# Two-layer hybrid attention transformer step on prompt and latent tokens

A Trainium2 kernel in Tile, and a series of changes to it. Each change is traced through the code, then its result is given.

The kernel runs two transformer layers over three token blocks `TB`, two of 512 latent tokens and one of 256 prompt tokens, with the operands of the projection and feed-forward matmuls split into a high and a low part. `Weights` streams raw weights over `sp` into two `wraw` slots and one `wrawx` slot and turns them into units in four `whl` slots. The feed-forward forms seven products per hidden unit for the latent blocks from sums of quadrants, stores their hidden rows to DRAM through `spill`, and reads them back with `load_h` for the down projection. SBUF tags are reused in turn: the x0, x1 and x2 tags hold residuals, then T4, T3 and scratch, then the residuals reloaded by `load_x`. The scheduler orders accesses by tracked dependencies, and the next tile of a one-slot tag waits until every accessor of the earlier one is done.

## The inputs

The reference program's inputs, by name, type and shape:

~~~text
x_prompt: float32 [1, 256, 1024]
x_sample: float32 [1, 1024, 1024]
cache_a_k: float32 [1, 1, 512, 8, 64]
cache_a_v: float32 [1, 1, 512, 8, 64]
cache_c_k: float32 [1, 1, 512, 4, 64]
cache_c_v: float32 [1, 1, 512, 4, 64]
c: float32 [1, 1024]
c_ctx: float32 [1024]
w_mod: float32 [2, 1024, 6144]
b_mod: float32 [2, 6144]
norm_mix: float32 [2, 1024]
norm_ffn: float32 [2, 1024]
w_in_ab: float32 [1, 1024, 2048]
rpb_a: float32 [1, 8, 15, 31]
w_pool: float32 [1, 4, 128, 128]
pool_scale: float32 [1, 512]
w_out_ab: float32 [1, 1024, 1024]
w_in_c: float32 [1, 1024, 1536]
sink_c: float32 [1, 16]
w_out_c: float32 [1, 1024, 1024]
w_gate_up: float32 [2, 1024, 5632]
w_down: float32 [2, 2816, 1024]
norm_final: float32 [1024]
~~~

## The kernel

This version passes the check below. Parts that the changes do not touch are left out, as marked.

~~~python
from contextlib import ExitStack
import numpy as np
import concourse.bass as bass
import concourse.tile as tile
from concourse import mybir
from concourse._compat import with_exitstack
F32 = mybir.dt.float32
F32R = mybir.dt.float32r
BF = mybir.dt.bfloat16
AF = mybir.ActivationFunctionType
OP = mybir.AluOpType
AX = mybir.AxisListType
PSUM = bass.MemoryType.PSUM
DRAM = bass.MemoryType.DRAM
D = 1024
LAT = 1024
PROMPT = 256
TOK = LAT + PROMPT
PAST = 512
KTOK = PAST + TOK
HID = 2816
NHC = HID // 128
AH = 8
CH = 16
CKV = 4
EPS = 1e-6
SHIFT = 48
BIG = 3e38
NEG = -1e30
TB = [(0, 512), (512, 512), (1024, 256)]
COND = [0, 0, 1]
SWAP = [i ^ 16 for i in range(32)]
WINDOWS = (2, 4, 8, 16)
HEADS = [(8 * (c // 4) + c % 4, 8 * (c // 4) + 4 + c % 4) for c in range(8)]
PADL = 8
UW = PADL + LAT + 16 + PROMPT + 8
UPOS = [PADL, PADL + 512, PADL + LAT + 16]
# ... lines 38 to 74 left out
def units(w):
    k, n = w.shape
    return w.reshape(k // 128, 128, n // 128, 128).transpose(2, 1, 0, 3).reshape(n // 128, 128, k)
def lay_out(x):
# ... lines 79 to 96 left out
    o["w_gu"] = np.stack([units(f["w_gate_up"][l]) for l in range(2)], 0)
    wd = f["w_down"].reshape(2, NHC, 128, 8, 128).transpose(0, 2, 3, 1, 4)
    o["w_down"] = np.stack([np.concatenate(
        [wd[l, :, m:m + 4, 0:2].reshape(128, 1024) for m in (0, 4)]
        + [wd[l, :, m:m + 2, q:q + 4].reshape(128, 1024) for q in range(2, NHC, 4) for m in range(0, 8, 2)], 0).reshape(NHC, 128, 1024)
        for l in range(2)], 0)
    o["w_pool"] = f["w_pool"][0].transpose(1, 0, 2)
# ... lines 104 to 111 left out
def hybrid_step(ctx: ExitStack, tc: tile.TileContext, I: dict, O: list):
# ... lines 113 to 116 left out
    consts = ctx.enter_context(tc.tile_pool(name="consts", bufs=1))
    dr = ctx.enter_context(tc.tile_pool(name="dr", bufs=1, space=DRAM))
    rawp = ctx.enter_context(tc.tile_pool(name="raw", bufs=2))
    apool = ctx.enter_context(tc.tile_pool(name="apool", bufs=1))
    def open_pool(name, bufs=1, side=None, space=None):
        es = ExitStack()
        kw = dict(name=name, bufs=bufs, reuse_waits="tile")
        if side:
            kw["side"] = side
        if space is not None:
            kw["space"] = space
        p = es.enter_context(tc.tile_pool(**kw))
        p_close = es.close
        return p, p_close
    padr = ctx.enter_context(tc.tile_pool(name="padr", bufs=1, side="right"))
    padr.tile([128, 16], F32, name="pad")
    consts.tile([128, 8], F32, name="padl")
    ident = consts.tile([128, 128], F32, name="ident")
    sp.dma_start(ident, I["ident"])
    ones = consts.tile([128, 64], F32, name="ones")
    dve.memset(ones, 1.0)
    eps = consts.tile([128, 1], F32, name="eps")
    dve.memset(eps, EPS)
    cond_raw = consts.tile([128, 8, 2], F32, name="cond_raw")
    sp.dma_start(cond_raw, I["cond"])
    nx, close_nx = open_pool("nx", side="right")
    cond = nx.tile([128, 8, 32], F32, name="cond")
# ... lines 144 to 146 left out
    bmod = consts.tile([128, 2, 48], F32, name="bmod")
    sp.dma_start(bmod, I["b_mod"])
    norms = consts.tile([128, 5, 8], F32, name="norms")
    sp.dma_start(norms, I["norms"])
    pscale = consts.tile([128, 4], F32, name="pscale")
    sinkt = consts.tile([128, CH], F32, name="sinkt")
    modv = consts.tile([128, 2, 48, 2], F32, name="modv")
    moda = consts.tile([128, 2, 2, 8, 2], F32, name="moda")
    shd = consts.tile([128, 2, 4], F32, name="shd")
    def slab(ti, j):
        p, n = apool if j == 0 or ti == 0 else bpool, TB[ti][1]
        pad = SHIFT if ti == 2 else 0
        t = p.tile([128, 8 * n + (64 if pad else 0)], F32R, name=f"A{ti}{j}")
        return t[:, pad:pad + 8 * n].rearrange("p (i c n) -> p i c n", i=2, c=4)
    class Acts:
        def __init__(self, ti):
            self.ti, self.t = ti, {}
        def half(self, j):
            if j not in self.t:
                self.t[j] = slab(self.ti, j)
            return self.t[j]
        def part(self, i, k):
            return self.half(k // 4)[:, i, k % 4, :]
    class Background:
        def __init__(self):
            self.q = []
        def add(self, key, f, ready=0):
            self.q.append((key, ready, f))
        def space(self, key, n):
            for _ in range(n):
                self.add(key, lambda: None)
        def step(self, n=1, now=1 << 30):
            for _ in range(n):
                if not self.q or self.q[0][1] > now or self.q.pop(0)[2]():
                    return
        def need(self, key):
            while any(e[0] == key for e in self.q):
                self.q.pop(0)[2]()
        def flush(self):
            while self.q:
                self.q.pop(0)[2]()
    bg = Background()
    class Weights:
        def __init__(self, jobs, on_pool=()):
            self.on_pool, self.p, self.early, self.xraw, self.st = on_pool, None, None, None, None
            self.raws, self.units, self.hl, self.raw = [], [], {}, {}
            self.live = {"r": 0, "x": 0}
            pairs = [i for i, j in enumerate(jobs) if isinstance(j, tuple)]
            for i, j in enumerate(jobs):
                if not isinstance(j, tuple):
                    self.units.append(("u", len(self.raws)))
                    self.raws.append((j, "r"))
                elif i == pairs[0]:
                    r = []
                    for k, ap in enumerate(a for m in pairs for a in jobs[m]):
                        r.append(len(self.raws))
                        self.raws.append((ap, "x" if k % 3 == 2 else "r"))
                    first = [(k, m) for k in ("G", "AB", "U") for m in range(2)]
                    first = [(c, m) for k, m in first for c in k]
                    for k, m in first + [(k, m) for m in range(2, len(pairs)) for k in "GABU"]:
                        self.units.append((k, r[2 * m]))
            self.nl = self.ns = self.pos = 0
            self.load()
        def load(self):
            while self.nl < len(self.raws):
                ap, k = self.raws[self.nl]
                if self.live[k] == {"r": 2, "x": 1}[k] or (k == "x" and self.xraw is None):
                    return
                r = (rawp if k == "r" else self.xraw).tile([128, 1024], F32, name="wraw" if k == "r" else "wrawx")
                sp.dma_start(r, ap)
                self.raw[self.nl] = r
                self.live[k] += 1
                self.nl += 1
        def free(self, r):
            self.raw.pop(r)
            self.live[self.raws[r][1]] -= 1
            self.load()
        def make(self):
            kind, r = self.units[self.ns]
            g = self.raw.get(r)
            if kind in "ABU":
                u = self.raw[r + 1]
            src = g
            if kind == "U":
                src = u
            elif kind == "A":
                src = self.st
                pool.tensor_tensor(src[:, 512:1024], u[:, 0:512], u[:, 512:1024], op=OP.add)
                pool.tensor_tensor(src[:, 0:512], g[:, 0:512], src[:, 512:1024], op=OP.subtract)
            elif kind == "B":
                pool.tensor_tensor(g[:, 0:512], g[:, 0:512], u[:, 0:512], op=OP.subtract)
                pool.tensor_tensor(g[:, 512:1024], g[:, 512:1024], self.st[:, 0:512], op=OP.add)
            if self.ns == 0 and self.early is not None:
                h = self.early.tile([128, 2, 1024], F32R, name="whl0")
            else:
                h = self.p.tile([128, 2, 1024], F32R, name="whl", bufs=4)
            act.activation(h[:, 0], src, AF.Copy)
            eng = pool if self.ns in self.on_pool else dve
            eng.tensor_tensor(h[:, 1], src, h[:, 0].bitcast(F32), op=OP.subtract)
            self.hl[self.ns] = h
            self.ns += 1
            if kind in ("u", "B"):
                self.free(r)
            elif kind == "U":
                self.free(r + 1)
        def split(self, upto):
            while self.ns <= min(upto, len(self.units) - 1):
                self.make()
        def take(self, n):
            i = self.pos
            self.pos += n
            self.split(i + n - 1)
            return [(j, self.hl.pop(j)) for j in range(i, i + n)]
        def done(self, i):
            self.split(i + 4)
    def dense_k(ps, w, A, ti, k):
        n = TB[ti][1]
# ... lines 264 to 268 left out
    def dense(ps, w, A, ti):
        for k in range(8):
            dense_k(ps, w, A, ti, k)
    def mod_load(p, l, j, k, n, bufs):
        t = p.tile([128, n, 512], F32, name="wmod", bufs=bufs)
        sp.dma_start(t, I["w_mod"][l, j, k:k + n].rearrange("k p c -> p k c"))
        return t
# ... lines 276 to 283 left out
    def mod_now(l, j, ts):
# ... lines 285 to 289 left out
        s = npool.tile([128, 512], F32, name="s2", bufs=3)
# ... lines 291 to 294 left out
        v = npool.tile([128, 32], F32, name="mv", bufs=2)[:, 0:8].rearrange("p (b x) -> p b x", x=2)
# ... lines 296 to 298 left out
        def __init__(self, t):
            self.t, self.i = t, 0
        def tile(self, *_, **__):
            self.i ^= 1
            return self.t[:, 512 * self.i:512 * self.i + 512].rearrange("p (a n) -> p a n", a=1)
    class Mod:
        def __init__(self, p, jobs, bufs, sums=None):
            self.p, self.bufs, self.sums = p, bufs, sums
            self.tiles = [(l, j, k) for l, j in jobs for k in range(8)]
            self.loaded, self.pos, self.nl = {}, 0, 0
            self.pending = []
            self.load(bufs)
        def load(self, upto):
            while self.nl < min(upto, len(self.tiles)):
                self.loaded[self.nl] = mod_load(self.p, *self.tiles[self.nl], 1, self.bufs)
                self.nl += 1
        def step(self):
            if self.pending:
                f = self.pending.pop(0)
                if f:
                    f()
                return True
            if self.pos >= len(self.tiles):
                return False
            l, j, k = self.tiles[self.pos]
            t = self.loaded.pop(self.pos)[:, 0]
            if k == 0:
                self.acc = [(self.sums or npool).tile([128, 512], F32, name="nacc", bufs=2) for _ in range(2)]
            for c, a in enumerate(self.acc):
                if k == 0:
                    dve.tensor_scalar(a, t, cond_raw[:, k, c:c + 1], 0.0, op0=OP.mult, op1=OP.add)
                else:
                    dve.scalar_tensor_tensor(a, t, cond_raw[:, k, c:c + 1], a, op0=OP.mult, op1=OP.add)
            self.pos += 1
            self.load(self.pos + self.bufs)
            if k == 7:
                acc, v = self.acc, npool.tile([128, 32], F32, name="mv", bufs=2)[:, 0:8].rearrange("p (b x) -> p b x", x=2)
                self.pending = [None, None, lambda: self.sum(acc[0], v, 0), lambda: self.sum(acc[1], v, 1),
                                lambda: mod_done(l, j, v)]
            return True
# ... lines 339 to 343 left out
        def all(self):
            while self.step():
                pass
    def mvec(l, six, k, c):
        return modv[:, l, 8 * six + k, c:c + 1]
    class Norm:
        def __init__(self, n):
            self.n = n
            self.acc = None
        def feed(self, xc, eng=pool):
            n = self.n
            if self.acc is None:
                self.acc = npool.tile([128, 512], F32, name="nacc", bufs=2)
                act.activation(self.acc[:, :n], xc, AF.Square)
            else:
                s = npool.tile([128, 512], F32, name="s2", bufs=3)
                act.activation(s[:, :n], xc, AF.Square)
                eng.tensor_tensor(self.acc[:, :n], self.acc[:, :n], s[:, :n], op=OP.add)
        def finish_a(self):
# ... lines 363 to 366 left out
            r = self.r = npool.tile([128, 32], F32, name="nr", bufs=2)
# ... lines 368 to 370 left out
        def finish_b(self):
            self.rstd = ps_tile()
            for b in range(self.n // 128):
                pe.transpose(self.rstd[:, 128 * b:128 * b + 128], self.r[:, 4 + b:5 + b].to_broadcast([128, 128]), ident)
    def norm_tasks(nm, x_of, l, k, ti, A, space=(0, 0)):
# ... lines 376 to 378 left out
        def apply(c):
            if c < 8:
                t[c] = npool.tile([128, 512], F32, name="s2", bufs=3)
# ... lines 382 to 387 left out
        def alloc():
            A[ti] = Acts(ti)
            return nm.finish_a()
# ... lines 391 to 396 left out
    def new_x(p, ti):
        if ti < 2:
            return [p.tile([128, 512], F32, name=f"x{ti}_{c}") for c in range(8)]
        t = [p.tile([128, 4, 256], F32, name=f"x2_{i}") for i in range(2)]
        return [t[c // 4][:, c % 4, :] for c in range(8)]
    def norm_parts(nm, x, l, ti, A, g2):
        n, c_ = TB[ti][1], COND[ti]
        xc = lambda c: x[ti][c]
        def scaled(c):
            dve.scalar_tensor_tensor(xc(c), xc(c), moda[:, l, 1, c, c_:c_ + 1], nm.rstd[:, :n], op0=OP.mult, op1=OP.mult)
        def high(c):
            act.activation(A[ti].part(0, c), xc(c), AF.Identity, bias=mvec(l, 3, c, c_))
        def low(c):
            dve.scalar_tensor_tensor(A[ti].part(1, c), xc(c), mvec(l, 3, c, c_), A[ti].part(0, c).bitcast(F32),
                                     op0=OP.add, op1=OP.subtract)
# ... lines 412 to 417 left out
        def two(hi, lo, src, eng=pool):
            act.activation(hi, src, AF.Copy)
            eng.tensor_tensor(lo, src, hi.bitcast(F32), op=OP.subtract)
        def alloc():
            A[ti] = Acts(ti)
            return nm.finish_a()
# ... lines 424 to 428 left out
        def temp(in0, scalar, in1, op0, op1):
            t = npool.tile([128, 512], F32, name="s2", bufs=3)
            dve.scalar_tensor_tensor(t, in0, scalar, in1, op0=op0, op1=op1)
            return t
        def instead(b, c):
            return [xp.tile([128, 512], F32R, name=f"x{b}_{k}") for k in (c, c + 4)]
        def q22(c):
            scaled(c + 4)
            high(c + 4)
            low(c + 4)
        def first(c):
            scaled(c)
            dve.tensor_tensor(x[0][c], xc(c), x[0][c], op=OP.subtract)
            two(A[1].half(0)[:, 0, c], A[1].half(0)[:, 1, c], x[0][c])
        def second(c):
            dve.scalar_tensor_tensor(x[0][c], x[0][c], mvec(l, 3, c + 4, 0), xc(c + 4), op0=OP.subtract, op1=OP.subtract)
            two(ts[:, 0, c], ts[:, 1, c], x[0][c], pool if c % 2 else dve)
        def third(c):
            t = temp(xc(c + 4), shd[:, l, c:c + 1], xc(c), OP.add, OP.subtract)
            t3[c] = instead(1, c)
            two(*t3[c], t)
        def fourth(c):
            t = temp(x[0][c + 4], mvec(l, 3, c + 4, 0), x[0][c], OP.add, OP.add)
            t4[c] = instead(0, c)
            two(*t4[c], t, pool if c % 2 else dve)
# ... lines 454 to 456 left out
        def __init__(self, n, segs, vs, out, nb=1, bias=None, sink=None):
            self.n, self.segs, self.vs, self.out, self.nb = n, segs, vs, out, nb
            self.bias, self.sink = bias, sink
    class Order:
        def __init__(self, lag, **slots):
            self.lag = lag
            self.free = {k: [0] * n for k, n in slots.items()}
            self.t = {e: 0 for e in (pe, act, dve, pool)}
            self.wait, self.ready = [], []
        def add(self, prio, on, emit, after=(), take=(), give=()):
            s = {"prio": prio, "on": on, "emit": emit, "after": list(after), "take": take, "give": give, "end": None}
            self.wait.append(s)
            return s
        def run(self):
            lag = self.lag
            while self.wait or self.ready:
                for s in [s for s in self.wait if all(d["end"] is not None for d in s["after"])]:
                    self.wait.remove(s)
                    self.ready.append(s)
# ... lines 476 to 497 left out
    def interleave(long, short):
        return long[:8] + short + long[8:]
    def attention(p, us, NP, NT, NR, NB, lag, early, spare, bias_ns, lead):
        psS, c1 = attn_psum
        NU = len(us)
        S, P, M, T, B, PO = {}, {}, {}, {}, {}, {}
        def scores(a):
            bg.need(a)
            for u in (a, a + 1):
                S[u] = psS.tile([128, 1024], F32, name="ps_s", bufs=2)
# ... lines 508 to 512 left out
        def least(u):
            g, n, s = us[u], us[u].n, S[u]
            m = M[u] = p.tile([128, 8], F32, name="sm", bufs=8)
# ... lines 516 to 522 left out
            P[u] = p.tile([128, 896], F32, name="sP", bufs=NP)
            dve.tensor_tensor_reduce(out=P[u][:, 0:n], in0=S.pop(u)[:, 0:n], in1=B.pop(u), scale=1.0,
                                     scalar=BIG if g.sink is None else g.sink(), op0=OP.add, op1=OP.min, accum_out=mn)
        def exps(u):
# ... lines 527 to 531 left out
            if g.bias is None:
                P[u] = p.tile([128, 896], F32, name="sP", bufs=NP)
# ... lines 534 to 549 left out
        def transposes(u, lo, hi):
            nb = us[u].nb
            if lo == 0:
                T[u] = (p.tile([128, 896], F32, name="sT", bufs=NT) if nb == 1 else
                        p.tile([128, 512], F32, name="sR", bufs=NR))
            pt = T[u, lo] = psS.tile([128, 512], F32, name="ps_t", bufs=2)
# ... lines 556 to 564 left out
        def values(a, b, j0, j1, last):
            if j0 == 0:
                PO[a] = psS.tile([128, 512], F32, name="ps_o", bufs=2)
# ... lines 568 to 578 left out
        def in_turn(on, emit, after, take=(), give=()):
            r = tail[0] = o.add((0, 0), {pe: on}, emit, list(after) + ([tail[0]] if tail[0] else []), take, give)
            return r
# ... lines 582 to 629 left out
    def hi_lo(hi, lo, src):
        act.activation(hi, src, AF.Copy)
        dve.tensor_tensor(lo, src, hi.bitcast(F32), op=OP.subtract)
    def split_out(p, dst, src, scale=1.0):
        n = dst.shape[-1]
        t = p.tile([128, 2, 512], F32R, name="stg", bufs=4 if p is st_pool else 3)
        hi, lo = t[:, 0, 0:n], t[:, 1, 0:n]
        act.activation(hi, src, AF.Copy, scale=scale)
        if isinstance(scale, float) and scale == 1.0:
            dve.tensor_tensor(lo, src, hi.bitcast(F32), op=OP.subtract)
        else:
            dve.scalar_tensor_tensor(lo, src, scale, hi.bitcast(F32), op0=OP.mult, op1=OP.subtract)
        sp.dma_start(dst, t[:, :, 0:n].bitcast(F32))
    class Slots:
        def __init__(self, shape, names):
            self.shape, self.names, self.pools, self.i = shape, names, {}, 0
        def add(self, pool, *names):
            for n in names:
                self.pools[n] = pool
        def tile(self):
            n = self.names[self.i % len(self.names)]
            self.i += 1
            return self.pools[n].tile(self.shape, F32R, name=n, bufs=1)
    def parts_in(slots, src):
        t = slots.tile()
        sp.dma_start(t.bitcast(F32), src)
        return t
    def part(t, h, a, n):
        return lambda i: t[64 * h:64 * h + 64, i, a:a + n]
    GROUPS = [2, 4, 4, 4, 4, 4]
    def ff_jobs(l):
        gu = I["w_gu"][l]
        return [(gu[i], gu[NHC + i]) for i in range(NHC)] + [I["w_down"][l, i] for i in range(NHC)]
    def out_proj(W, x, l, A, md, xr, ready):
        nms = [Norm(n) for _, n in TB]
# ... lines 665 to 667 left out
        for g in range(2):
            ws = W.take(4)
            for ti, (o, n) in enumerate(TB):
                for j, (wi, w) in enumerate(ws):
# ... lines 672 to 680 left out
                    if ti == 2:
                        W.done(wi)
                    if md is not None and g == 0:
                        md.step()
                        md.step()
                    bg.step((5, 5, 4 if j else 1)[ti])
                if g == 1:
                    if ti == 0:
# ... lines 689 to 691 left out
                        bg.q += t
                    else:
                        q = bg.q
                        bg.q = t[:1] + q[:1] + t[1:2] + q[1:2]
                        q, t = q[2:], t[2:]
                        while q or t:
                            bg.q += t[:2] + q[:1]
                            q, t = q[1:], t[2:]
        return A2, g2
    def ffn(W, l, x, A, g2, tail, md, xr):
        gq, xp, t2, t3, t4 = g2
        hd = [[dr.tile([128, 2, c, n], F32, name=f"hd{l}_{q}_{ti}") for ti, (_, n) in enumerate(TB)]
              for q, c in enumerate(GROUPS)]
        half = lambda t: lambda i, c: t[:, i, c]
        quad = {"Q11": half(A[0].half(0)), "Q21": half(A[0].half(1)), "Q22": half(A[1].half(1)), "T1": half(A[1].half(0)),
                "T2": half(t2), "T3": lambda i, c: t3[c][i], "T4": lambda i, c: t4[c][i]}
        H, now = {}, [0]
        def mstep():
            if md is not None and now[0] > 1:
                md.step()
        def prod(w, off, name):
            pt = ps_tile()
            t = quad[name]
            for c in range(4):
                wh, wl = w[:, 0, off + 128 * c:off + 128 * c + 128], w[:, 1, off + 128 * c:off + 128 * c + 128]
                pe.matmul(pt, wh, t(0, c), start=(c == 0), stop=False)
                pe.matmul(pt, wh, t(1, c), start=False, stop=False)
                pe.matmul(pt, wl, t(0, c), start=False, stop=(c == 3))
            return pt
        def place(i, ti):
            return hd[(i + 2) // 4][ti][:, :, i if i < 2 else (i + 2) % 4, :]
        def spill(i, ti, src):
            h = xp.tile([128, 2, 512], F32R, name="x2_1")
            hi_lo(h[:, 0], h[:, 1], src)
            sp.dma_start(place(i, ti), h.bitcast(F32))
        def load_h(q, ti):
            t = slab(ti, q % 2) if ti == 2 else slab(q % 2, ti)
            n = GROUPS[q]
            sp.dma_start(t[:, :, 0:n, :].bitcast(F32), hd[q][ti])
            H[q, ti] = t
        def load_x(ti):
            x[ti] = new_x(xp, ti)
            for c in range(8):
                sp.dma_start(x[ti][c], xr[ti][:, c, :])
        def front(i, s):
            now[0] = i
            s["G"] = W.take(1)[0]
            w = s["G"][1]
            bg.need((0, 7))
            m = prod(w, 0, "Q11")
            a = s["a"] = gq.tile([128, 512], F32, name="ea", bufs=2)
            act.activation(a, m, AF.Copy)
            bg.step(6 if i else 2)
            mstep()
            m = prod(w, 512, "Q21")
            c = s["c"] = gq.tile([128, 512], F32, name="ec", bufs=2)
            dve.tensor_tensor(c, a, m, op=OP.add)
            act.activation(c, c, AF.Silu)
            bg.step(6)
        def prompt_gate(i, s):
            wi, w = s["G"]
            pg = ps_tile()
            dense(pg, w, A, 2)
            sg = s["sg"] = (npool.tile([128, 512], F32, name="nacc", bufs=2) if i < 2 else
                            npool.tile([128, 512], F32, name="s2", bufs=3))
            act.activation(sg[:, 0:256], pg[:, 0:256], AF.Silu)
            W.done(wi)
            bg.step(2)
        def up_prompt(i, s, w):
            pu, sg = ps_tile(), s["sg"]
            dense(pu, w, A, 2)
            dve.tensor_tensor(sg[:, 0:256], sg[:, 0:256], pu[:, 0:256], op=OP.mult)
            h = gq.tile([128, 2, 256], F32R, name="ph", bufs=1)
            hi_lo(h[:, 0], h[:, 1], sg[:, 0:256])
            sp.dma_start(place(i, 2), h.bitcast(F32))
        def c21(i, s, w, v):
            m = prod(w, 512, "T4")
            dve.tensor_tensor(v, v, m, op=OP.add)
            dve.tensor_tensor(s["c"], s["c"], v, op=OP.mult)
            spill(i, 0, s["c"])
        def c12(i, a, z):
            act.activation(a, a, AF.Silu)
            dve.tensor_tensor(a, a, z, op=OP.mult)
            spill(i, 1, a)
        def begin():
            for i in range(2):
                front(i, S[i])
            for i in range(2):
                prompt_gate(i, S[i])
            ws = W.take(4)
            wa, wb = ws[0::2], ws[1::2]
            W.st = xp.tile([128, 1024], F32, name="x2_0")
            bg.need("Q22")
            m3 = [prod(wb[0][1], 512, "Q22")]
            bg.need("T1")
            m5 = [prod(wa[i][1], 512, "T1") for i in range(2)]
            bg.need("T2")
            for i in range(2):
                m = prod(wa[i][1], 0, "T2")
                dve.tensor_tensor(S[i]["a"], S[i]["a"], m, op=OP.add)
                if i == 0:
                    W.done(wa[0][0])
            bg.need("T4")
            for i in range(2):
                a = S[i]["a"]
                if i == 1:
                    m3.append(prod(wb[1][1], 512, "Q22"))
                m = prod(wb[i][1], 0, "T3")
                v, z = (npool.tile([128, 512], F32, name="s2", bufs=3) for _ in range(2))
                dve.tensor_tensor(v, a, m, op=OP.add)
                W.done(wb[i][0])
                if i == 0:
                    W.done(wa[1][0])
                dve.tensor_tensor(a, a, m5[i], op=OP.add)
                dve.tensor_tensor(z, v, m5[i], op=OP.add)
                dve.tensor_tensor(a, a, m3[i], op=OP.add)
                c12(i, a, z)
                wi, w = W.take(1)[0]
                up_prompt(i, S[i], w)
                c21(i, S[i], w, v)
                W.done(wi)
        def back(i, s):
            last = i == NHC - 1
            a, c = s["a"], s["c"]
            wi, w = W.take(1)[0]
            m = prod(w, 0, "T2")
            dve.tensor_tensor(a, a, m, op=OP.add)
            mstep()
            m = prod(w, 512, "T1")
            z = npool.tile([128, 512], F32, name="s2", bufs=3)
            act.activation(z, m, AF.Copy)
            W.done(wi)
            mstep()
            (wi, w), (ui, uw) = W.take(2 if last else 1) + ([] if last else [(None, None)])
            if last:
                up_prompt(i, s, uw)
                load_h(0, 2)
            m = prod(w, 0, "T3")
            v = npool.tile([128, 512], F32, name="s2", bufs=3)
            dve.tensor_tensor(v, a, m, op=OP.add)
            pool.tensor_tensor(a, a, z, op=OP.add)
            pool.tensor_tensor(z, v, z, op=OP.add)
            mstep()
            if last:
                load_x(1)
            m = prod(w, 512, "Q22")
            dve.tensor_tensor(a, a, m, op=OP.add)
            c12(i, a, z)
            W.done(wi)
            mstep()
            if not last:
                ui, uw = W.take(1)[0]
                up_prompt(i, s, uw)
            c21(i, s, uw, v)
            W.done(ui)
            mstep()
        def down(q):
            n = 8 // GROUPS[q]
            if q < NQ - 1:
                for m in range(0, 8, n):
                    wi, w = W.take(1)[0]
                    for k in range(n):
                        for ti in range(3):
                            mix(q, m + k, ti, w, 128 * GROUPS[q] * k, None)
                    W.done(wi)
                return
            ws = W.take(4)
            for ti in range(3):
                nm = Norm(TB[ti][1])
                for m in range(8):
                    mix(q, m, ti, ws[m // 2][1], 512 * (m % 2), nm)
                    bg.step(2)
                    if ti == 2 and m % 2:
                        W.done(ws[m // 2][0])
                tail(ti, nm)
        def mix(q, m, ti, w, off, nm):
            n, t, nk = TB[ti][1], H[q, ti], GROUPS[q]
            pt = ps_tile()
            for k in range(nk):
                wh, wl = w[:, 0, off + 128 * k:off + 128 * k + 128], w[:, 1, off + 128 * k:off + 128 * k + 128]
                pe.matmul(pt[:, :n], wh, t[:, 0, k], start=(k == 0), stop=False)
                pe.matmul(pt[:, :n], wh, t[:, 1, k], start=False, stop=False)
                pe.matmul(pt[:, :n], wl, t[:, 0, k], start=False, stop=(k == nk - 1))
            xc = x[ti][m]
            dve.scalar_tensor_tensor(xc, pt[:, :n], mvec(l, 5, m, COND[ti]), xc, op0=OP.mult, op1=OP.add)
            if nm is not None:
                nm.feed(xc)
            elif ti == 0:
                mstep()
        NQ = len(GROUPS)
        S = [{} for _ in range(NHC)]
        begin()
        if md is not None:
            md = Mod(Halves(wp.tile([128, 1024], F32, name="st")), md, 2)
        for i in range(2, NHC):
            front(i, S[i])
            if i == NHC - 1:
                load_h(0, 0)
                load_h(0, 1)
            prompt_gate(i, S[i])
            back(i, S[i])
        load_x(0)
        load_x(2)
        for ti in range(3):
            load_h(1, ti)
        for q in range(NQ):
            down(q)
            if q == NQ - 2 and md is not None:
                md.all()
            if q + 2 < NQ:
                for ti in range(3):
                    load_h(q + 2, ti)
    def psum_dense(name):
        ps, close = open_pool(name, space=PSUM)
        return lambda: ps.tile([128, 512], F32, name="psd", bufs=8), close
# ... lines 907 to 912 left out
    xin = [nx.tile([128, 8, n], F32, name=f"xin{ti}") for ti, (_, n) in enumerate(TB)]
    wp, close_wp = open_pool("w0")
    m0, close_m0 = open_pool("m0")
    for c in range(0, 8, 2):
        sp.dma_start(xin[0][:, c:c + 2, :], I["xt"][:, c:c + 2, 0:512])
    wm = {2: [mod_load(m0, 0, 2, k, 4, 4) for k in (0, 4)]}
    W = Weights([I["w_in_ab"][col[k] + i] for k, i in order0])
    W.p = wp
    wm[0] = [mod_load(m0, 0, 0, k, 4, 4) for k in (0, 4)]
    x0 = Norm(512)
# ... lines 923 to 928 left out
    A = [Acts(0), None, None]
    def apply0(c):
        t = npool.tile([128, 512], F32, name="s2", bufs=3)
# ... lines 932 to 959 left out
    close_m0()
    st_pool, close_st = open_pool("st0")
    qd = [dr.tile([128, 2, TOK], F32, name=f"qd{i}") for i in range(4)]
    kd = [dr.tile([128, 2, KTOK], F32, name=f"kd{i}") for i in range(4)]
    vd = [dr.tile([128, 18, 128], F32, name=f"vd{i}") for i in range(4)]
    yd = dr.tile([128, 2, 4, TOK], F32, name="yd")
    uy = None
    md = Mod(st_pool, [(0, j) for j in range(4, 10)], 4)
    for ti in (1, 2):
        nm = Norm(TB[ti][1])
        for c in range(8):
            bg.add((ti, 0), lambda c=c, nm=nm, ti=ti: nm.feed(xin[ti][:, c, :], dve))
        norm_tasks(nm, lambda c, ti=ti: xin[ti][:, c, :], 0, 0, ti, A)
    def v_out(hp, ti, vg, blocks):
        for b in range(0, len(blocks), 4):
            v = up.tile([128, 4, 128], F32, name="vst", bufs=2)
# ... lines 976 to 986 left out
    def in_out(kind, i, pt, ti):
# ... lines 988 to 991 left out
        if kind in "kv" and ti == 2:
            t = st_pool.tile([128, PROMPT], F32, name="pst", bufs=2)
            act.activation(t, pt[:, :n], AF.Copy)
            sp.dma_start((ak_out if kind == "k" else av_out)[128 * i:128 * i + 128, :], t)
        if kind == "k":
            split_out(st_pool, kd[i][:, :, PAST + o:PAST + o + n], pt[:, :n])
        elif kind == "q":
            if ti < 2:
                t = npool.tile([128, 512], F32, name="s2", bufs=3)
                act.activation(t.rearrange("p (c a b) -> p c a b", c=4, a=8),
                               pt.rearrange("p (a c b) -> p c a b", a=8, c=4)[:, :, ::-1, ::-1], AF.Copy, scale=-0.125)
                split_out(st_pool, qd[i][:, :, o:o + n], t)
            else:
                split_out(st_pool, qd[i][:, :, o:o + n], pt[:, :n], -0.125)
        elif ti == 2:
            bg.add("v", lambda: v_out(i, 2, None, [t[:, 0:128], t[:, 128:256]]))
        else:
            vg = up.tile([128, 4, 256], F32, name="vg", bufs=2)
# ... lines 1010 to 1014 left out
    def ctx_keys(hp):
        t = npool.tile([128, PAST], F32, name="s2", bufs=3)
        sp.dma_start(t, I["kca"][128 * hp:128 * hp + 128, :])
        split_out(st_pool, kd[hp][:, :, 0:PAST], t)
    def pool_mix(g):
        w = WINDOWS[g]
        cur, cl = uy[:, g], (0, UW)
        s = 1
        while s < w:
            d = up.tile([128, UW], F32, name="us", bufs=2)
# ... lines 1025 to 1029 left out
        t = up.tile([128, 2, 2, 8], F32, name="ue", bufs=2)
# ... lines 1031 to 1046 left out
    def load_g(hp):
        gt = prep[hp]["G"] = (p if hp % 2 else ra).tile([128, 16, 2, 48], F32, name="G", bufs=1)
# ... lines 1049 to 1053 left out
    def load_k(hp):
        prep[hp]["K"] = parts_in(kslots, kd[hp])
    def load_q(hp):
        prep[hp]["Q"] = parts_in(qslots, qd[hp])
    side = []
    pos = 0
    for gi, size in enumerate((4, 2, 2, 2, 2, 2, 2)):
# ... lines 1061 to 1089 left out
        if gi == 0:
            close_nx()
            yp, close_yp = open_pool("yp", side="right")
            uy = yp.tile([128, 4, UW], F32, name="uy")
            up, close_up = open_pool("upool", side="right")
            wpool = up.tile([128, 4, 128], F32, name="wpool")
            sp.dma_start(wpool, I["w_pool"])
            sp.dma_start(pscale, I["pool_scale"])
            cntt = up.tile([128, 4, 2, 8], F32, name="cntt")
# ... lines 1099 to 1128 left out
    W = Weights([I["w_out_ab"][u] for u in range(8)] + ff_jobs(0) + [I["w_in_c"][col[k] + i] for k, i in order1],
                (118, 119, 120, 121))
    A = [Acts(ti) for ti in range(3)]
# ... lines 1132 to 1140 left out
    maskb = p.tile([128, 6, 384], BF, name="maskb")
    pool.dma_start(maskb, I["mask_a"].rearrange("p (a b) -> p a b", a=6))
    gbs = [p.tile([128, 896], F32, name=f"gb{i}") for i in range(3)]
    for b in gbs:
        pool.memset(b[:, 0:PAST], 0.0)
    def load_v(hp, name):
        n, bufs, label = {"c": (4, 2, "Vc"), "p": (2, 2, "Vp")}.get(name, (4, 3, "V"))
        v = prep[hp]["V"][name] = p.tile([128, n, 128], F32, name=label, bufs=bufs)
# ... lines 1149 to 1178 left out
    def mix_b(ti):
        o, n = TB[ti]
        for i in range(2):
            pool.dma_start(A[ti].half(1)[:, i], yd[:, i, :, o:o + n])
    def bias_tile(hp, rh, cb, h):
# ... lines 1184 to 1187 left out
        b = gbs[0]
        gbs.append(gbs.pop(0))
        pool.tensor_tensor(b[:, PAST:].rearrange("p (r c) -> p r c", c=32),
                           maskb[:, 3 * rh + ct, :].rearrange("p (r c) -> p r c", c=32),
# ... lines 1192 to 1194 left out
    for hp in range(4):
        us_p = []
        us_l = []
        for cb in range(4):
            for rh in range(2):
                for h in range(2):
                    def segs(h=h, hp=hp, rh=rh, cb=cb):
                        K = prep[hp]["K"]
                        q = part(prep[hp]["Q"], h, 512 * rh + 128 * cb, 128)
                        cs = (0, 8, 24, 32)[cb]
                        def near(i):
                            k = K[64 * h:64 * h + 64, i, PAST:PAST + LAT].rearrange("p (r c) -> p r c", c=64)
                            return k[:, 4 * rh:4 * rh + 12, cs:cs + 32]
                        return [(0, PAST, q, part(K, h, 0, PAST)), (PAST, 384, q, near)]
                    def vs(h=h, hp=hp, rh=rh, cb=cb):
                        V = prep[hp]["V"]
                        r = [V["c"][:, i, 64 * h:64 * h + 64] for i in range(4)]
                        return r + [V[cb][:, rh + t, 64 * h:64 * h + 64] for t in range(3)]
                    def out(k, po, hp=hp, rh=rh, cb=cb):
# ... lines 1214 to 1216 left out
                        mix_out(k, d, v)
                    us_l.append(Unit(896, segs, vs, out, bias=lambda h=h, hp=hp, rh=rh, cb=cb: bias_tile(hp, rh, cb, h)))
        for h in range(2):
            def segs(h=h, hp=hp):
                return [(PROMPT * b, PROMPT, part(prep[hp]["Q"], h, LAT + 128 * b, 128),
                         part(prep[hp]["K"], h, PAST + LAT, PROMPT)) for b in range(2)]
            def vs(h=h, hp=hp):
                return [prep[hp]["V"]["p"][:, i, 64 * h:64 * h + 64] for i in range(2)]
            def out(k, po, hp=hp):
                mix_out(k, [A[2].part(i, hp) for i in range(2)], po[:, 0:PROMPT])
            us_p.append(Unit(2 * PROMPT, segs, vs, out, nb=2))
        us += interleave(us_l, us_p)
    attention(p, us, 4, 4, 2, 3, 80, 3, 1000, 950, 100)
# ... lines 1230 to 1235 left out
    npool, close_np = open_pool("np1")
    wp, close_wp = open_pool("w1")
    W.p = wp
    mix_b(1)
    mix_b(2)
    mp, close_m = open_pool("md", side="right")
    md = Mod(mp, [(0, 10), (0, 11)], 3, mp)
    def gu_pool(W, xp, closes):
        def ready():
            for f in closes:
                f()
            gq, close = open_pool("gq", side="right")
            W.xraw = gq
            W.st = wp.tile([128, 1024], F32, name="st")
            W.load()
            closers.append(close)
            return gq, xp, gq.tile([128, 2, 4, 512], F32R, name="T2"), {}, {}
        return ready
    closers = []
    xr = [dr.tile([128, 8, n], F32, name=f"xr0_{ti}") for ti, (_, n) in enumerate(TB)]
    A, g2 = out_proj(W, xt, 0, A, md, xr, gu_pool(W, nxt["xp"], [md.all, close_m, nxt["w"]]))
    md = [(1, j) for j in range(12)]
    xs = [dr.tile([128, 8, n], F32, name=f"xs_{ti}") for ti, (_, n) in enumerate(TB)]
    A1 = [None] * 3
    def tail0(ti, nm):
        for c in range(8):
            sp.dma_start(xs[ti][:, c, :], xt[ti][c])
        norm_tasks(nm, lambda c: xt[ti][c], 1, 0, ti, A1, (1, 1))
    ffn(W, 0, xt, A, g2, tail0, md, xr)
    closers.pop()()
    A = A1
    p, close_p = open_pool("in1")
    rope = p.tile([128, 2, LAT], F32, name="rope")
    sp.dma_start(rope, I["rope"].rearrange("p (a b) -> p a b", a=2))
    qd1 = [dr.tile([128, 2, TOK], F32, name=f"qe{i}") for i in range(8)]
    kd1 = [dr.tile([128, 2, KTOK], F32, name=f"ke{i}") for i in range(2)]
    vd1 = [dr.tile([128, 10, 128], F32, name=f"ve{i}") for i in range(2)]
    def v_out1(i, ti, t):
# ... lines 1274 to 1278 left out
        v = p.tile([128, 4, 128], F32, name="vst", bufs=1)
        act.activation(v[:, 0:m, :].rearrange("p a b -> p (a b)"), pt[:, 0:n], AF.Copy)
        sp.dma_start(vd1[i][:, o // 128:o // 128 + m, :], v[:, 0:m, :])
    def in_out1(kind, i, pt, ti):
        o, n = TB[ti]
        sc = -0.125 if kind == "q" else 1.0
        dst = qd1[i][:, :, o:o + n] if kind == "q" else kd1[i][:, :, PAST + o:PAST + o + n]
        if kind == "q" and ti == 2:
            split_out(p, dst, pt[:, :n], sc)
            return
        t = p.tile([128, 512], F32, name="rt", bufs=2)
# ... lines 1290 to 1292 left out
        if kind == "v":
            side.append(lambda: v_out1(i, ti, t))
            return
        if ti < 2:
            r = npool.tile([128, 512], F32, name="s2", bufs=3)
# ... lines 1298 to 1302 left out
    def ctx_keys1(i):
        t = p.tile([128, PAST], F32, name="rt", bufs=2)
        sp.dma_start(t, I["kcc"][128 * i:128 * i + 128, :])
        split_out(p, kd1[i][:, :, 0:PAST], t)
# ... lines 1307 to 1310 left out
    def load_k1(j):
        prep1[j]["K"] = parts_in(kslots, kd1[j])
    def load_q1(c):
        QS1[c] = parts_in(qslots, qd1[c])
    pos = 0
    for gi, size in enumerate((4, 2, 2, 2, 2)):
# ... lines 1317 to 1333 left out
        if gi == 3:
# ... lines 1335 to 1338 left out
            maskc = ra.tile([128, 2 * PAST + 640], BF, name="maskc")
# ... lines 1340 to 1350 left out
    W = Weights([I["w_out_c"][u] for u in range(8)] + ff_jobs(1))
    A = [Acts(ti) for ti in range(3)]
# ... lines 1353 to 1356 left out
    def load_v1(j):
        V = prep1[j]["V"] = p.tile([128, 14, 128], F32, name="V1", bufs=2)
        sp.dma_start(V[:, 10:14, :], I["vcc"][:, :, 128 * j:128 * j + 128])
        sp.dma_start(V[:, 0:10, :], vd1[j])
    us = []
    for c in range(8):
# ... lines 1363 to 1371 left out
        for i in range(8):
# ... lines 1373 to 1375 left out
            for h in range(2):
                def segs(st=st, h=h, c=c, i=i, b0=b0, nl=nl):
                    q = part(QS1[c], h, 128 * i, 128)
                    return [(0, PAST, q, part(st["K"], h, 0, PAST)), (PAST, nl, q, part(st["K"], h, PAST + 128 * b0, nl))]
                def vs(st=st, h=h, b0=b0, b1=b1):
                    return [st["V"][:, t, 64 * h:64 * h + 64] for t in [10, 11, 12, 13] + list(range(b0, b1))]
                def out(k, po, c=c, i=i):
                    o = 128 * (i % 4)
                    mix_out(k, [A[i // 4].part(m, c)[:, o:o + 128] for m in range(2)], po[:, 0:128])
                us_l.append(Unit(PAST + nl, segs, vs, out, bias=lambda m0=m0, nl=nl: maskc[:, m0:m0 + PAST + nl],
                                 sink=lambda h=h, c=c: sinkt[:, 2 * c + h:2 * c + h + 1]))
        for h in range(2):
            def segs(st=st, h=h, c=c):
                return [(PROMPT * b, PROMPT, part(QS1[c], h, LAT + 128 * b, 128), part(st["K"], h, PAST + LAT, PROMPT))
                        for b in range(2)]
            def vs(st=st, h=h):
                return [st["V"][:, t, 64 * h:64 * h + 64] for t in (8, 9)]
            def out(k, po, c=c):
                mix_out(k, [A[2].part(m, c) for m in range(2)], po[:, 0:PROMPT])
# ... lines 1395 to 1410 left out
    xr = [dr.tile([128, 8, n], F32, name=f"xr1_{ti}") for ti, (_, n) in enumerate(TB)]
# ... lines 1412 to 1432 left out
_INS = ["x_prompt", "x_sample", "cache_a_k", "cache_a_v", "cache_c_k", "cache_c_v", "c", "c_ctx", "w_mod", "b_mod",
        "norm_mix", "norm_ffn", "w_in_ab", "rpb_a", "w_pool", "pool_scale", "w_out_ab", "w_in_c", "sink_c", "w_out_c",
        "w_gate_up", "w_down", "norm_final"]
_OUTS = [(128, 8, TOK), (512, PROMPT), (512, PROMPT), (256, PROMPT), (256, PROMPT)]
def kernel(**inputs):
# ... lines 1438 to 1444 left out
    for name, a in laid.items():
        arrays[f"in_{name}_dram"] = a
        I[name] = nc.dram_tensor(f"in_{name}_dram", a.shape, _mybir.dt.from_np(a.dtype), kind="ExternalInput").ap()
    for i, shape in enumerate(_OUTS):
        O.append(nc.dram_tensor(f"out_{i}_dram", shape, _mybir.dt.float32, kind="ExternalOutput").ap())
# ... lines 1450 to 1458 left out
~~~

## The check

Each version is built for the chip and then run in the instruction-level simulator with its race detector on. The run must end, and the outputs must be finite and agree with the reference within bounds. A version can fail by a data race (a PSUM bank conflict among them), a semaphore race, a deadlock, NaN or inf, wrong values, a read of memory that it has not written, or a refusal by the build. The simulator fills memory that was never written with NaN and refuses most reads of bytes that still belong to an earlier tile. Tile gives a tile its slot at its first write; tiles of one tag take their slots in the order in which the code first writes them, while other ready work may be reordered; a deadlock over slots is found when the kernel is built.

## Change 1, to the kernel above

~~~diff
--- before.py
+++ after.py
@@ -747,7 +747,7 @@
             c = s["c"] = gq.tile([128, 512], F32, name="ec", bufs=2)
             dve.tensor_tensor(c, a, m, op=OP.add)
             act.activation(c, c, AF.Silu)
-            bg.step(6)
+            bg.step(5)
         def prompt_gate(i, s):
             wi, w = s["G"]
             pg = ps_tile()
@@ -776,8 +776,10 @@
         def begin():
             for i in range(2):
                 front(i, S[i])
+                W.split(10 + i)
             for i in range(2):
                 prompt_gate(i, S[i])
+                bg.step(3)
             ws = W.take(4)
             wa, wb = ws[0::2], ws[1::2]
             W.st = xp.tile([128, 1024], F32, name="x2_0")
@@ -834,6 +836,9 @@
             mstep()
             if last:
                 load_x(1)
+            if last:
+                c21(i, s, uw, v)
+                load_x(0)
             m = prod(w, 512, "Q22")
             dve.tensor_tensor(a, a, m, op=OP.add)
             c12(i, a, z)
~~~

The change calls c21 and load_x(0) after load_x(1) in the last back(), ahead of the existing c21 call, adds W.split(10 + i) and bg.step(3) in begin(), and shortens a bg.step in front(). Two things are to be checked: whether c21 runs exactly once per hidden unit, before load_x(0) takes T4's x0 slots, and whether units made by W.split find W.st live and whl slots free.

The new block under `if last:` calls `c21(i, s, uw, v)` and then `load_x(0)`. The older `c21(i, s, uw, v)` still stands after the `if not last:` block at function level, so units 2 to 20 run it once and unit 21 runs it twice. `c21` works in place: `v` gains the T4 product m, `s["c"]` is multiplied by `v`, and `spill(i, 0, s["c"])` stores it.

With u = v + m, the first call stores c·u. The second adds m again and stores c·u·(u + m) into the same `place(21, 0)`. T4's x0 slots are released only after the second product, so m is the same both times. Since (21 + 2) // 4 is 5, `load_h(5, 0)` fetches this row.

For `W.split`, `W.done(wi)` in `out_proj` with `wi` 4 to 7 already ran `split(8)` to `split(11)`, so `ns` is 12. Both new calls make no unit and touch neither `W.st` nor a `whl` slot.

`down(5)` therefore adds a wrong hidden row to every chunk of `x[0]`, and the latent output is wrong.

Verdict: it gives wrong values.

Result: the version gave wrong values.

~~~text
output 0 (1, 256, 1024): relative error 2.153e-06 (under 2e-2 is asked for); farthest at (0, 194, 474): -0.33208587765693665 for -0.3320543169975281
output 1 (1, 1024, 1024): relative error 3.456e-01 (under 2e-2 is asked for); farthest at (0, 463, 272): -2.0499207973480225 for 4.677474498748779
output 2 (1, 1, 256, 8, 64): relative error 2.084e-06 (under 2e-2 is asked for); farthest at (0, 0, 4, 1, 42): -3.6307179927825928 for -3.630746603012085
output 3 (1, 1, 256, 8, 64): relative error 2.053e-06 (under 2e-2 is asked for); farthest at (0, 0, 69, 3, 40): -4.081358432769775 for -4.081387042999268
output 4 (1, 1, 256, 4, 64): relative error 2.006e-06 (under 2e-2 is asked for); farthest at (0, 0, 178, 2, 35): 0.67946457862854 for 0.6794479489326477
[cut]
~~~

## Change 2, to the kernel above

~~~diff
--- before.py
+++ after.py
@@ -888,10 +888,9 @@
             if i == NHC - 1:
                 load_h(0, 0)
                 load_h(0, 1)
+                load_x(2)
             prompt_gate(i, S[i])
             back(i, S[i])
-        load_x(0)
-        load_x(2)
         for ti in range(3):
             load_h(1, ti)
         for q in range(NQ):
@@ -964,7 +963,7 @@
     vd = [dr.tile([128, 18, 128], F32, name=f"vd{i}") for i in range(4)]
     yd = dr.tile([128, 2, 4, TOK], F32, name="yd")
     uy = None
-    md = Mod(st_pool, [(0, j) for j in range(4, 10)], 4)
+    md = Mod(st_pool, [(0, j) for j in range(4, 8)], 4)
     for ti in (1, 2):
         nm = Norm(TB[ti][1])
         for c in range(8):
@@ -1239,7 +1238,7 @@
     mix_b(1)
     mix_b(2)
     mp, close_m = open_pool("md", side="right")
-    md = Mod(mp, [(0, 10), (0, 11)], 3, mp)
+    md = Mod(mp, [(0, 8), (0, 9)], 3, mp)
     def gu_pool(W, xp, closes):
         def ready():
             for f in closes:
~~~

The change moves load_x(2) ahead of the last prompt_gate, drops the load_x(0) call after the loop, and shortens the layer-0 Mod job lists to j 4–7 and 8–9. Two things are to be checked: whether each x[ti] that mix updates is reloaded into slots that spill and W.st no longer need, and whether every modv column read through mvec(0, 5, ...) is written.

`mix` updates `x[ti][m]`. `load_x` now runs only for 1 and 2, so `x[0]` keeps the tiles it had on entry to `ffn`. `fourth(c)` reads them and then asks for new x0 tiles through `instead(0, c)`. No `bufs=` is passed and `open_pool` defaults to one slot. The old x0_0 is now last used by `mix(5, 0, 0)` and `tail`.

The circle closes: T4's x0_0 waits for the old x0_0, that tile waits for `down()`, `down()` waits for the rows `c21` spills, and `c21` multiplies T4. With the products stopped, units are no longer consumed and both `wraw` slots stay taken.

`load_x(2)` holds a second circle: its x2_1 stands before unit 21's spills, yet lives until `mix` in `down(5)`, which needs them. T4 belongs to `begin()`, so it is met first.

For `modv`, twelve jobs cover 48 columns, four each. `mvec(0, 5, ...)` reads columns 40 to 47, while jobs 10 and 11 are in neither list. Those columns stay unwritten, but the build stops before any run.

Verdict: it deadlocks.

Result: the version deadlocked.

~~~text
DeadlockException: Deadlock detected!
Tile wraw_6337 (needed by I-6338, InstDMACopy from kernel.py::216) is waiting for a slot of tag 'wraw' (without tag= or offset=, a tile's tag is its name) of pool 'raw' (bufs=2); all of that tag's slots are held by wraw_5520, wraw_6032.
Tile x0_0_6193 (needed by I-6195, InstActivation from kernel.py::419) is waiting for a slot of tag 'x0_0' (without tag= or offset=, a tile's tag is its name) of pool 'x0' (bufs=1); all of that tag's slots are held by x0_0_4626.
If the tiles on a line above must be live at the same time, raise bufs= for their tag or give some of them another tag.
  line 1449, in kernel: with _tile.TileContext(nc) as tc:
~~~

## Change 3, to the kernel above

~~~diff
--- before.py
+++ after.py
@@ -780,9 +780,8 @@
                 prompt_gate(i, S[i])
             ws = W.take(4)
             wa, wb = ws[0::2], ws[1::2]
-            W.st = xp.tile([128, 1024], F32, name="x2_0")
             bg.need("Q22")
-            m3 = [prod(wb[0][1], 512, "Q22")]
+            m3 = [prod(wb[i][1], 512, "Q22") for i in range(2)]
             bg.need("T1")
             m5 = [prod(wa[i][1], 512, "T1") for i in range(2)]
             bg.need("T2")
@@ -794,8 +793,6 @@
             bg.need("T4")
             for i in range(2):
                 a = S[i]["a"]
-                if i == 1:
-                    m3.append(prod(wb[1][1], 512, "Q22"))
                 m = prod(wb[i][1], 0, "T3")
                 v, z = (npool.tile([128, 512], F32, name="s2", bufs=3) for _ in range(2))
                 dve.tensor_tensor(v, a, m, op=OP.add)
@@ -882,7 +879,7 @@
         S = [{} for _ in range(NHC)]
         begin()
         if md is not None:
-            md = Mod(Halves(wp.tile([128, 1024], F32, name="st")), md, 2)
+            md = Mod(Halves(xp.tile([128, 1024], F32, name="x2_0")), md, 2)
         for i in range(2, NHC):
             front(i, S[i])
             if i == NHC - 1:
~~~

The change leaves W.st on the wp tile st, issues both Q22 products together in begin(), and places the Halves of Mod in the xp tile x2_0. Two things are to be checked: whether the last Mod access to x2_0 comes before load_x(2) first writes its own x2_0, and whether the psd slots suffice while both m3 and both m5 products are held.

`Halves` hands out two halves of one tile, so its x2_0 is held until `Mod` reads its last block. Twelve jobs of 8 blocks plus 5 `pending` entries make 156 steps. Units 2 to 21 call `mstep()` six times each, so 120 steps precede `load_x(2)`: 75 blocks read, 77 loaded. The other 19 loads come from `mstep()` in `mix`, behind `load_x(2)` in the code, on a tag with one slot.

`load_x(2)` waits on `sp` for x2_0. `tc.manual_schedule()` keeps the written order on `sp`, so the 19 `mod_load` transfers stay behind it. `mix(0, 0, 2)` cannot update `x[2][0]`, and the order that `tc.manual_schedule()` keeps on VectorE holds later drains and `Mod` reads behind that update. Undrained products fill all eight psd slots, and the four `whl` units are not given back. `Mod` never reaches its last block, so x2_0 is never released.

In `begin()` psd does suffice: `m3` and `m5` hold four of eight, and each other product is drained by the next line of `act` or `dve`. The build deadlocks in `down()`.

Verdict: it deadlocks.

Result: the version deadlocked.

~~~text
DeadlockException: Deadlock detected!
Tile whl_11033 (needed by I-11034, InstActivation from kernel.py::243) is waiting for a slot of tag 'whl' (without tag= or offset=, a tile's tag is its name) of pool 'w1' (bufs=4); all of that tag's slots are held by whl_10721, whl_10761, whl_10858, whl_10885.
Tile x2_0_10909 (needed by I-10911, InstDMACopy from kernel.py::735) is waiting for a slot of tag 'x2_0' (without tag= or offset=, a tile's tag is its name) of pool 'x0' (bufs=1); all of that tag's slots are held by x2_0_6636.
Tile psd_11017 (needed by I-11018, InstMatmult from kernel.py::869) is waiting for a slot of tag 'psd' (without tag= or offset=, a tile's tag is its name) of pool 'ps1' (bufs=8); all of that tag's slots are held by psd_10944, psd_10952, psd_10963, psd_10971, psd_10979, psd_10990, psd_10998, psd_11006.
[cut]
~~~

## Change 4, to the kernel above

~~~diff
--- before.py
+++ after.py
@@ -782,7 +782,7 @@
             wa, wb = ws[0::2], ws[1::2]
             W.st = xp.tile([128, 1024], F32, name="x2_0")
             bg.need("Q22")
-            m3 = [prod(wb[0][1], 512, "Q22")]
+            m3 = [prod(wb[i][1], 512, "Q22") for i in range(2)]
             bg.need("T1")
             m5 = [prod(wa[i][1], 512, "T1") for i in range(2)]
             bg.need("T2")
@@ -794,8 +794,6 @@
             bg.need("T4")
             for i in range(2):
                 a = S[i]["a"]
-                if i == 1:
-                    m3.append(prod(wb[1][1], 512, "Q22"))
                 m = prod(wb[i][1], 0, "T3")
                 v, z = (npool.tile([128, 512], F32, name="s2", bufs=3) for _ in range(2))
                 dve.tensor_tensor(v, a, m, op=OP.add)
@@ -882,7 +880,7 @@
         S = [{} for _ in range(NHC)]
         begin()
         if md is not None:
-            md = Mod(Halves(wp.tile([128, 1024], F32, name="st")), md, 2)
+            md = Mod(Halves(xp.tile([128, 1024], F32, name="x2_0")), md, 2)
         for i in range(2, NHC):
             front(i, S[i])
             if i == NHC - 1:
~~~

The change issues both Q22 products together in begin() and moves the Halves of Mod from the wp tile st to an xp tile named x2_0. Two things are to be checked: whether the uses of x2_0 by W.st, Halves and load_x(2) follow one another without overlap, and whether the psd slots suffice while both m3 and both m5 products are held.

`begin()` binds `W.st` to x2_0. After `begin()`, `Mod` calls `self.load(bufs)`, whose `mod_load` first writes the x2_0 of `Halves`. The last `W.done(wi)` in `begin()` has `wi` 15 and runs `split(19)`, which ends at pair 2's U unit. The A and B units of pairs 3 to 21 still use `W.st`, so the first x2_0 is released only after pair 21's B unit. The tag has one slot.

`mod_load` waits on `sp` for that slot. Under `tc.manual_schedule()`, what is written after it on `sp` stays behind it. With two `wraw` and one `wrawx` slots, only pair 3 and pair 4's gate are loaded ahead of it; pair 4's up weights and all later ones stand behind. `front(2)` also issues `dve.tensor_scalar` on the missing block, and the order that `tc.manual_schedule()` keeps on VectorE holds `dve.tensor_tensor(c, a, m, op=OP.add)` behind it. Pair 21's B unit is never made, and x2_0 never comes free.

For psd, `m3` and `m5` hold four of eight slots and the other products are drained at once. The build deadlocks on x2_0.

Verdict: it deadlocks.

Result: the version deadlocked.

~~~text
DeadlockException: Deadlock detected!
Tile x2_0_6637 (needed by I-6638, InstDMACopy from kernel.py::274) is waiting for a slot of tag 'x2_0' (without tag= or offset=, a tile's tag is its name) of pool 'x0' (bufs=1); all of that tag's slots are held by x2_0_6376.
If the tiles on a line above must be live at the same time, raise bufs= for their tag or give some of them another tag.
  line 1448, in kernel: with _tile.TileContext(nc) as tc:
~~~

## Change 5, to the kernel above

~~~diff
--- before.py
+++ after.py
@@ -782,7 +782,7 @@
             wa, wb = ws[0::2], ws[1::2]
             W.st = xp.tile([128, 1024], F32, name="x2_0")
             bg.need("Q22")
-            m3 = [prod(wb[0][1], 512, "Q22")]
+            m3 = [prod(wb[i][1], 512, "Q22") for i in range(2)]
             bg.need("T1")
             m5 = [prod(wa[i][1], 512, "T1") for i in range(2)]
             bg.need("T2")
@@ -794,8 +794,6 @@
             bg.need("T4")
             for i in range(2):
                 a = S[i]["a"]
-                if i == 1:
-                    m3.append(prod(wb[1][1], 512, "Q22"))
                 m = prod(wb[i][1], 0, "T3")
                 v, z = (npool.tile([128, 512], F32, name="s2", bufs=3) for _ in range(2))
                 dve.tensor_tensor(v, a, m, op=OP.add)
~~~

The change issues the second Q22 product directly after the first in begin(), instead of in the second pass of the later loop. Two things are to be checked: whether the psd slots suffice for every product from begin() and bg while both m3 and both m5 are held, and whether wb[1] and all of Q22 are written before the second product reads them.

`psum_dense` gives psd eight slots. From here `m3` and `m5` hold four: the first pass of the last loop drains `m5[0]` and `m3[0]`, the second drains `m5[1]` and `m3[1]`. Every other product there, T2, T3, T4 and `pu`, is read by the next `dve` line, so one more slot serves them in turn. A norm holds one as `self.rstd`; even one for each of three token blocks gives 4 + 1 + 3 = 8. The reads of T2, T3, T4 and `pu` wait for no later psd tile, so the slots suffice.

After eight projection units come G0, G1, A0, B0, A1, B1, so `wb[1]` is unit 13. `prompt_gate(1)` calls `W.done(9)`, which runs `split(13)`, and `W.take(4)` follows it. Units 8 and 9 are finished by then, and 10 to 13 fill the four `whl` slots. `bg.need("Q22")` empties the queue of that key before either product, and the first already reads all four chunks. `first(c)` writes `A[1].half(0)`, not `half(1)`. The second product reads written data, and unit 13 still lives until its T3 product.

Verdict: it passes the check.

Result: the version passed the check.

## Change 6, to the kernel above

~~~diff
--- before.py
+++ after.py
@@ -692,10 +692,10 @@
                         bg.q += t
                     else:
                         q = bg.q
-                        bg.q = t[:1] + q[:1] + t[1:2] + q[1:2]
-                        q, t = q[2:], t[2:]
+                        bg.q = q[:1] + t[:1] + q[1:3] + t[1:2]
+                        q, t = q[3:], t[2:]
                         while q or t:
-                            bg.q += t[:2] + q[:1]
+                            bg.q += q[:1] + t[:2]
                             q, t = q[1:], t[2:]
         return A2, g2
     def ffn(W, l, x, A, g2, tail, md, xr):
@@ -707,7 +707,7 @@
                 "T2": half(t2), "T3": lambda i, c: t3[c][i], "T4": lambda i, c: t4[c][i]}
         H, now = {}, [0]
         def mstep():
-            if md is not None and now[0] > 1:
+            if md is not None and 1 < now[0] < NHC - 1:
                 md.step()
         def prod(w, off, name):
             pt = ps_tile()
@@ -721,9 +721,14 @@
         def place(i, ti):
             return hd[(i + 2) // 4][ti][:, :, i if i < 2 else (i + 2) % 4, :]
         def spill(i, ti, src):
-            h = xp.tile([128, 2, 512], F32R, name="x2_1")
+            if i < NHC - 1:
+                h = xp.tile([128, 2, 512], F32R, name="x2_1")
+            elif ti == 0:
+                h = gq.tile([128, 2, 512], F32R, name="wrawx")
+            else:
+                h = gq.tile([128, 2, 4, 512], F32R, name="T2")[:, :, 0]
             hi_lo(h[:, 0], h[:, 1], src)
-            sp.dma_start(place(i, ti), h.bitcast(F32))
+            pool.dma_start(place(i, ti), h.bitcast(F32))
         def load_h(q, ti):
             t = slab(ti, q % 2) if ti == 2 else slab(q % 2, ti)
             n = GROUPS[q]
@@ -741,7 +746,7 @@
             m = prod(w, 0, "Q11")
             a = s["a"] = gq.tile([128, 512], F32, name="ea", bufs=2)
             act.activation(a, m, AF.Copy)
-            bg.step(6 if i else 2)
+            bg.step(5 if i else 3)
             mstep()
             m = prod(w, 512, "Q21")
             c = s["c"] = gq.tile([128, 512], F32, name="ec", bufs=2)
~~~

The change reorders the bg.q merge, adjusts a bg.step, limits mstep to units before the last, issues spill stores from pool, and gives the last unit's spills the gq tiles wrawx and T2. Two things are to be checked: whether each task in bg.q follows every task whose result it needs, and whether the last reads of the earlier wrawx and T2 precede those spills.

The merge now emits q0, t0, q1, q2, t1 and then one entry of `q` and two of `t` per round. Each list keeps its own order and each entry appears once. Against the order before, entries of `q` move only ahead of entries of `t`. `q` was queued before `t` was merged, so a task such as `first`, which reads `x[0][c]`, finds earlier results no later than it did. `bg.need` still pops everything in front of a key.

`wrawx` serves raws with `k % 3 == 2`. Of 44 pair raws the last is 41, pair 20's up weights, read for the U unit taken in `back(20)`; 42 and 43 use `wraw`. T2's last read is `prod(w, 0, "T2")` at the top of `back(21)`. `c12` then takes T2 and `c21` takes `wrawx`, both after those reads, and each one-slot tag passes on when they end. `gq` is closed only after `ffn`.

Under the narrower `mstep`, units 2 to 20 give 19 · 6 = 114 of 156 steps. `md.all()` after `down(4)` runs the remaining 42 before `down(5)` and `tail`.

Verdict: it passes the check.

Result: the version passed the check.
